# A change to a kernel

A Trainium2 kernel in Tile. Each change is traced through the code before it is run; then its result is given, and at the end why.

## The inputs

From the reference program:

~~~python
D_MODEL = 1024
BATCH = 1
SEQ = 256
DEPTH = 1
SB_HEADS = 8
SB_HEAD_DIM = 64
SB_WIDTH = SB_HEADS * SB_HEAD_DIM
DIFF_HEADS = 4
DIFF_HEAD_DIM = 64
DIFF_V_DIM = 2 * DIFF_HEAD_DIM
DIFF_QK_WIDTH = DIFF_HEADS * 2 * DIFF_HEAD_DIM
DIFF_V_WIDTH = DIFF_HEADS * DIFF_V_DIM
N_BRANCHES = 2
IN_WIDTH = 3 * SB_WIDTH + 2 * DIFF_QK_WIDTH + DIFF_V_WIDTH + N_BRANCHES * D_MODEL
Q_BLOCK = 128
N_EXPERTS = 32
TOP_K = 4
D_EXPERT = D_MODEL
SWIGLU_LIMIT = 7.0
SWIGLU_ALPHA = 1.702
RMS_EPS = 1e-6
N_MOD = 6
kernel_name = 'hybrid_sb_diffattn_moe_block'
_drawn_inputs = setup_inputs
def setup_inputs(seed: int = 0) -> dict:
    key = jax.random.key(seed)
    ks = jax.random.split(key, 24)
    D = D_MODEL
    L = DEPTH
    def nrm(k, shape, std):
        return jax.random.normal(k, shape, jnp.float32) * std
    return {
        'x': nrm(ks[0], (BATCH, SEQ, D), 1.0),
        'c': nrm(ks[1], (BATCH, D), 1.0),
        'w_mod': nrm(ks[2], (L, D, N_MOD * D), 0.5 * D ** -0.5),
        'b_mod': nrm(ks[3], (L, N_MOD * D), 0.01),
        'g_pre_mix': 1.0 + nrm(ks[4], (L, D), 0.05),
        'g_post_mix': 1.0 + nrm(ks[5], (L, D), 0.05),
        'w_in': nrm(ks[6], (L, D, IN_WIDTH), D ** -0.5),
        'lambda_q1': nrm(ks[7], (L, DIFF_HEAD_DIM), 0.1),
        'lambda_k1': nrm(ks[8], (L, DIFF_HEAD_DIM), 0.1),
        'lambda_q2': nrm(ks[9], (L, DIFF_HEAD_DIM), 0.1),
        'lambda_k2': nrm(ks[10], (L, DIFF_HEAD_DIM), 0.1),
        'g_subln': 1.0 + nrm(ks[11], (L, DIFF_V_DIM), 0.05),
        'w_branch_sb': nrm(ks[12], (L, SB_WIDTH, D), SB_WIDTH ** -0.5),
        'w_branch_diff': nrm(ks[13], (L, DIFF_V_WIDTH, D), DIFF_V_WIDTH ** -0.5),
        'w_out': nrm(ks[14], (L, D, D), D ** -0.5),
        'g_pre_ffn': 1.0 + nrm(ks[15], (L, D), 0.05),
        'g_post_ffn': 1.0 + nrm(ks[16], (L, D), 0.05),
        'w_router': nrm(ks[17], (L, D, N_EXPERTS), D ** -0.5),
        'b_router': nrm(ks[18], (L, N_EXPERTS), 0.01),
        'w_gate_up': nrm(ks[19], (L, N_EXPERTS, D, 2 * D_EXPERT), D ** -0.5),
        'b_gate_up': nrm(ks[20], (L, N_EXPERTS, 2 * D_EXPERT), 0.01),
        'w_down': nrm(ks[21], (L, N_EXPERTS, D_EXPERT, D), D_EXPERT ** -0.5),
        'b_down': nrm(ks[22], (L, N_EXPERTS, D), 0.01),
    }
def setup_inputs(seed=0):
    import zlib
    import numpy as np
    out = dict(_drawn_inputs(seed))
    spreads = {}
    factors = {'lambda_k1': 200.0,
     'lambda_q2': 8.0,
     'lambda_k2': 8.0,
     'g_post_ffn': 4.062,
     'b_router': 2.814,
     'b_gate_up': 8.0,
     'b_down': 8.0,
     'lambda_q1': 64.0}
    for name, (base, spread) in spreads.items():
        noise = np.random.default_rng([zlib.crc32(name.encode()), seed]).standard_normal(out[name].shape)
        drawn = base * np.exp(spread * noise) if base else spread * noise
        out[name] = __import__('jax').numpy.asarray(drawn.astype(out[name].dtype))
    for name, factor in factors.items():
        out[name] = (out[name] * factor).astype(out[name].dtype)
    return out
~~~

## The kernel

This version passes the check below. Parts that the changes do not touch are left out, as marked.

~~~python
from contextlib import ExitStack
import concourse.bass as bass
import concourse.tile as tile
from concourse import mybir
from concourse._compat import with_exitstack
FT = mybir.dt.float32
FR = mybir.dt.float32r
I32 = mybir.dt.int32
U32 = mybir.dt.uint32
AF = mybir.ActivationFunctionType
OP = mybir.AluOpType
AX = mybir.AxisListType
PSUM = bass.MemoryType.PSUM
D = 1024
S = 256
NK = D // 128
E = 32
TOPK = 4
EPS = 1e-6
LAM_INIT = 0.2
N_SPLIT = 2
EXP_LN = "natural_log_exp_and_others"
N_LATE = 6
CHUNKS = ((64, 32), (96, 32), (128, 64), (192, 64))
class Slots:
    def __init__(self, nc):
        self.nc = nc
        self.items = []
        self.queue = {}
        self.gone = set()
        self.pools = {}
        self.tiles = {}
        self.issued = 0
    def occupant(self, name, slot):
        self.queue.setdefault(slot, []).append(name)
    def add(self, src, shape, slot, pieces=1):
        self.items.append((src, shape, slot, pieces))
        self.occupant(len(self.items) - 1, slot)
        return len(self.items) - 1
    def ready(self, name, slot):
        q = self.queue[slot]
        at = q.index(name)
        return slot in self.pools and all(o in self.gone for o in q[:at])
    def pump(self):
        while self.issued < len(self.items):
            src, shape, slot, pieces = self.items[self.issued]
            if not self.ready(self.issued, slot):
                return
            t = self.pools[slot].tile([128] + list(shape), FT, name=f"w{slot}", tag=f"w{slot}")
            n = shape[0] // pieces
            for i in range(pieces):
                self.nc.sync.dma_start(t[:, i * n:(i + 1) * n], src[:, i * n:(i + 1) * n])
            self.tiles[self.issued] = t
            self.issued += 1
    def again(self, i, slot):
        src, shape, _, _ = self.items[i]
        self.tiles[i] = self.pools[slot].tile([128] + list(shape), FT, name=f"w{slot}", tag=f"w{slot}")
        self.nc.sync.dma_start(self.tiles[i], src)
    def data(self, name, slot, shape, dt=FT):
        assert self.ready(name, slot), name
        return self.pools[slot].tile(shape, dt, name=name, tag=f"w{slot}")
    def done(self, *names):
        self.gone.update(names)
        self.pump()
    def get(self, i):
        return self.tiles[i]
@with_exitstack
def hybrid_layer(ctx: ExitStack, tc: tile.TileContext, x, c, w_mod, b_mod, g_pre_mix, g_post_mix,
# ... lines 69 to 73 left out
    W = Slots(nc)
    def rows_of(src, q, n):
        return src[q * n * 128:(q + 1) * n * 128].rearrange("(k p) f -> p k f", p=128)
    def mod_item(g, q, slot):
        c0, width = MODS[g]
        n = 4096 // width
        i_mod.setdefault(g, []).append(W.add(rows_of(w_mod[0, :, c0:c0 + width], q, n), (n, width), slot,
                                             2 if g == "a" and q == 3 else 1))
    MODS = {"a": (0, 2048), "g": (2048, 1024), "h": (3072, 1024), "s": (4096, 1024), "f": (5120, 1024)}
    i_mod, i_win = {}, []
# ... lines 84 to 88 left out
    for g in range(10):
        if g in between:
            mod_item(*between[g], 1 if g % 2 else 3)
        i_win.append(W.add(w_in[0, :, g * 512:(g + 1) * 512].rearrange("(k p) f -> p k f", p=128), (8, 512),
                           win_slot[g], 4 if g == 0 else 1))
    for name, slot in (("sb", 4), ("df", 5), ("gt", 6), ("yT", 7)):
        W.occupant(name, slot)
# ... lines 96 to 100 left out
    def moe_slot():
        return order[(len(W.items) - i_moe) % len(order)]
    i_gu, i_dn = {}, {}
    for j in range(E + 1):
        if j < E:
            i_gu[j] = [W.add(rows_of(w_gate_up[0, j], q, 2), (2, 2048), moe_slot()) for q in range(4)]
        if j > 0:
            i_dn[j - 1] = [W.add(rows_of(w_down[0, j - 1], q, 4), (4, D), moe_slot(), 4 if j == E and q else 1)
                           for q in range(2)]
    early = ctx.enter_context(tc.tile_pool(name="early", bufs=1))
    for slot in range(8):
        W.pools[slot] = early
    keep = ctx.enter_context(tc.tile_pool(name="keep", bufs=1))
    small = ctx.enter_context(tc.tile_pool(name="small", bufs=2))
    nc.scalar.preload_act_table_set(EXP_LN)
    rows = keep.tile([89, 128], FT, name="rows")
# ... lines 117 to 124 left out
    xt = keep.tile([128, 2, D], FT, name="xt")
    nc.sync.dma_start(xt, x[0].rearrange("(t p) d -> p t d", p=128))
    W.pump()
    ident = keep.tile([128, 128], FT, name="ident")
# ... lines 129 to 131 left out
    ones = keep.tile([128, 128], FT, name="ones")
    nc.vector.memset(ones, 1.0)
    eps = keep.tile([128, 1], FT, name="eps")
    nc.vector.memset(eps, EPS)
    iota = keep.tile([128, S], FT, name="iota")
    nc.gpsimd.iota(iota, pattern=[[1, S]], base=0, channel_multiplier=0, allow_small_or_imprecise_dtypes=True)
    cols = keep.tile([128, 89], FT, name="cols")
    modc = keep.tile([128, 48], FT, name="modc")
    af = keep.tile([128, NK], FT, name="af")
    bcol = keep.tile([128, E * 16], FT, name="bcol")
    br = keep.tile([128, E], FT, name="br")
    nc.gpsimd.dma_start(br, bass.AP(tensor=b_router.tensor, offset=b_router.offset, ap=[[0, 128], [1, E]]))
    ggf = keep.tile([128, NK], FT, name="ggf")
    comb = keep.tile([128, 2, E], FT, name="comb")
    rank = keep.tile([128, 2, E], FT, name="rank")
    cnt = keep.tile([1, 2, E + 1], I32, name="cnt")
    rs = keep.tile([128, 2], FT, name="rs")
    m8 = keep.tile([128, 2, 8], FT, name="m8")
    oh = keep.tile([128, 2, TOPK, E], FT, name="oh")
    msk = keep.tile([128, 2, E], FT, name="msk")
    def col(name, n=NK):
        return cols[:, cuts[name]:cuts[name] + n]
    state_act = {}
    def rstd_of(ssum, n, name, w=1):
        r = small.tile([128, w], FT, name=name + "_r")
        nc.scalar.activation(r, ssum, AF.Ln, bias=eps, scale=1.0 / n)
        state_act["exp"] = nc.scalar.activation(r, r, AF.Exp, scale=-0.5)
        return r
    class Mod:
        def __init__(self, g, psp, sbp, mtag, ptag, stag):
            self.g, self.psp, self.sbp, self.ptag, self.stag = g, psp, sbp, ptag, stag
            self.c0, self.width = MODS[g]
            self.w = self.width // 4
            self.ps = psp.tile([128, self.w], FT, name="ps_mod", tag=mtag)
        def step(self, q):
            n = 4096 // self.width
            wt = W.get(i_mod[self.g][q])
            for kk in range(n):
                k = q * n + kk
                for s in range(4):
                    mm(self.ps[32 * s:32 * s + 32, :], cact[:, k, :], wt[:, kk, self.w * s:self.w * (s + 1)],
                       start=(k == 0), stop=(k == NK - 1), skip_group_check=True)
            W.done(i_mod[self.g][q])
        def spread(self, k):
            wt = W.get(i_mod[self.g][k // 4])[:, k % 4, :]
            if k == 0:
                self.acc = self.sbp.tile([128, self.width], FT, name="mod_acc", tag="macc", bufs=1)
                nc.vector.tensor_scalar(self.acc, wt, sg[:, k:k + 1], None, op0=OP.mult)
            else:
                nc.vector.scalar_tensor_tensor(self.acc, wt, sg[:, k:k + 1], self.acc, op0=OP.mult, op1=OP.add)
            if k % 4 == 3:
                W.done(i_mod[self.g][k // 4])
        def gather_spread(self):
            for s in range(4):
                mm(self.ps[32 * s:32 * s + 32, :], ones[:, :32], self.acc[:, self.w * s:self.w * (s + 1)],
                   start=True, stop=True, skip_group_check=True)
            self.finish()
        def finish(self):
            rw = self.sbp.tile([128, self.w], FT, name="mod_rows", tag=self.stag)
            nc.vector.tensor_copy(rw, self.ps)
            nj = self.w // 128
            pt = self.psp.tile([128, nj, 128], FT, name="ps_modt", tag=self.ptag)
# ... lines 194 to 201 left out
    def mod(m):
        return modc[:, 8 * m:8 * m + 8]
    def bcast_row(dst, colt, psp, ptag):
        for h in range(2):
            pb = psp.tile([128, 4, 128], FT, name="ps_bc", tag=ptag)
            for j in range(4):
                k = 4 * h + j
                nc.tensor.transpose(pb[:, j, :], colt[:, k:k + 1].to_broadcast([128, 128]), ident)
            nc.vector.tensor_copy(dst[h], pb.rearrange("p a b -> p (a b)"))
    left = ExitStack()
    mq = left.enter_context(tc.tile_pool(name="mixl", bufs=1))
    def close_left():
        left.close()
        W.pools[8] = W.pools[9] = ctx.enter_context(tc.tile_pool(name="late", bufs=1))
        W.pump()
    with tc.tile_pool(name="mix", bufs=1, side="right") as mp, \
            tc.tile_pool(name="work", bufs=3, side="right") as wk, \
            tc.tile_pool(name="psp", bufs=3, space=PSUM) as psp, tc.tile_pool(name="psa", bufs=4, space=PSUM) as psa, \
            tc.tile_pool(name="psm", bufs=1, space=PSUM) as psm:
        def proj_ps(shape, name):
            return psp.tile(shape, FT, name=name, tag="p")
        def att_ps(shape, name):
            return psa.tile(shape, FT, name=name, tag="a")
        def wk3(shape, name, dt=FT):
            return wk.tile(shape, dt, name=name, tag="tc", bufs=3)
        cact = mp.tile([128, NK, 32], FT, name="cact")
        wra = mp.tile([128, NK, E], FT, name="wra")
        cst = mp.tile([128, E], FT, name="cst")
        sumi = mp.tile([128, E], FT, name="sumi")
        nc.vector.tensor_reduce(sumi, ident.rearrange("p (s e) -> p e s", e=E), AX.X, OP.add)
        wr = mp.tile([128, NK, E], FT, name="wr")
        nc.gpsimd.dma_start(wr, w_router[0].rearrange("(k p) e -> p k e", p=128))
        nuinc = mp.tile([128, 128], FT, name="nuinc")
# ... lines 235 to 237 left out
        nones = mp.tile([128, 128], FT, name="nones")
        nc.vector.memset(nones, -1.0)
        dist = mp.tile([128, 384], FT, name="dist")
# ... lines 241 to 247 left out
        lv = mp.tile([128, 4, 64], FT, name="lv")
        for i, src in enumerate((lambda_q1, lambda_k1, lambda_q2, lambda_k2)):
            nc.gpsimd.dma_start(lv[:, i, :], bass.AP(tensor=src.tensor, offset=src.offset, ap=[[0, 128], [1, 64]]))
        pc = psm.tile([128, 128], FT, name="ps_c", tag="m")
        nc.tensor.transpose(pc[:, :89], rows, ident[:89, :89])
        nc.vector.tensor_copy(cols, pc[:, :89])
        sg = mp.tile([128, NK], FT, name="sg")
# ... lines 255 to 260 left out
        for t in range(2):
            ss = small.tile([128, 1], FT, name="ss")
# ... lines 263 to 273 left out
        W.done("y1")
        ma = Mod("a", psm, wk, "m", "m", "tc")
        for q in range(4):
            ma.step(q)
        ma.finish()
        am = mp.tile([128, NK], FT, name="am")
        nc.vector.scalar_tensor_tensor(am, mod(1), 1.0, col("g_pre_mix"), op0=OP.add, op1=OP.mult)
        hT = mq.tile([128, 2, NK, S], FR, name="hT", tag="hT")
# ... lines 282 to 287 left out
        def split(w):
            hi = mq.tile(list(w.shape), FR, name="whi", tag="wh", bufs=N_SPLIT)
            lo = mq.tile(list(w.shape), FR, name="wlo", tag="wl", bufs=N_SPLIT)
            nc.scalar.copy(hi, w)
            nc.vector.tensor_tensor(lo, w, hi.bitcast(FT), op=OP.subtract)
            return hi, lo
        def passes(w_pair, x_pair):
            return ((w_pair[0], x_pair[0]), (w_pair[0], x_pair[1]), (w_pair[1], x_pair[0]))
# ... lines 296 to 300 left out
        def split_ahead(n):
            while state["next"] < len(quarters) and len(ready) < n:
# ... lines 303 to 309 left out
                elif kind == "br":
                    w = wt[:, :, 256 * q:256 * q + 256]
                else:
                    w = wt[:, q // 2 * 2:q // 2 * 2 + 2, 512 * (q % 2):512 * (q % 2) + 512]
                ready.append(split(w))
# ... lines 315 to 317 left out
        def next_quarter():
            split_ahead(N_SPLIT)
            return ready.pop(0)
# ... lines 321 to 348 left out
        def to(dst, scale=None):
            def evac(f0, ps):
                if f0:
                    nc.vector.tensor_scalar(dst[:, f0:f0 + 2, :], ps, scale or 1.0, None, op0=OP.mult)
                else:
                    nc.scalar.activation(dst[:, f0:f0 + 2, :], ps, AF.Copy, scale=scale or 1.0)
            return evac
        data = {}
        def unit(u):
# ... lines 358 to 369 left out
            if g < 6:
                d = data["sb" if g < 3 else "df"][g % 3]
                if g % 3 == 2:
                    unit_V(g, q, d)
                else:
                    unit_T(g, q, to(d, None if g % 3 else 0.125))
            else:
                unit_T(g, q, to(data["gt"][:, 4 * (g - 6):4 * (g - 5), :]))
        sbt = {}
        def diagonal(t):
            dg = t.rearrange("p (a b) -> p a b", b=128)[:, 0:3:2, :]
            nc.gpsimd.affine_select(out=dg, in_=dg, pattern=[[0, 2], [1, 128]], compare_op=OP.is_gt, fill=0.0,
                                    base=0, channel_multiplier=-1)
        def sb_z(hp):
# ... lines 384 to 391 left out
            for s in range(2):
                ab = wk.tile([128, 384], FT, name="ab", tag="ta", bufs=4)
# ... lines 394 to 396 left out
                rm = wk.tile([128, 384], FT, name="rm", tag="tb", bufs=2)
                nc.vector.scalar_tensor_tensor(rm, pzs[s], 0.0, ab, op0=OP.max, op1=OP.add)
                diagonal(rm)
                rms.append(rm)
            sbt[hp] = (pzs, rms)
        def sb_c(hp):
            pzs, rms = sbt[hp]
            aTs = []
            for pz, rm in zip(pzs, rms):
                mm(pz, nuinc, rm, start=False, stop=False, skip_group_check=True)
                mm(pz[:, 128:256], nones, rm[:, 256:384], start=False, stop=True, skip_group_check=True)
                aT = wk3([128, 384], "aT")
                nc.scalar.activation(aT, pz, AF.Exp)
                diagonal(aT)
                aTs.append(aT)
            sbt[hp] = aTs
# ... lines 413 to 426 left out
        lp = mp.tile([128, 2, 64], FT, name="lp")
        nc.vector.tensor_tensor(lp, lv[:, 0:4:2, :], lv[:, 1:4:2, :], op=OP.mult)
        ls = mp.tile([128, 2], FT, name="ls")
        nc.vector.tensor_reduce(ls, lp, AX.X, OP.add)
        nc.scalar.activation(ls, ls, AF.Exp)
        lam = mp.tile([128, 1], FT, name="lam")
        nc.vector.tensor_tensor(lam, ls[:, 0:1], ls[:, 1:2], op=OP.subtract)
        nc.vector.tensor_scalar(lam, lam, LAM_INIT, None, op0=OP.add)
        gsub = mp.tile([128, 1], FT, name="gsub")
# ... lines 436 to 438 left out
        def df_z(h):
            qd, kd, _ = data["df"]
            slope = 2.0 ** (-2.0 * (h + 1))
            mx = small.tile([128, 2, 2], FT, name="mx")
            sm = small.tile([128, 2, 2], FT, name="sm")
# ... lines 444 to 449 left out
            for s in range(2):
                z = wk.tile([128, 384], FT, name="z", tag="ta", bufs=4)
                nc.vector.scalar_tensor_tensor(z, dist, slope, pzs[s], op0=OP.mult, op1=OP.add)
                for qb in range(2):
                    nc.vector.tensor_reduce(mx[:, s, qb:qb + 1], z[:, cut[qb]], AX.X, OP.max, negate=True)
                for qb in range(2):
                    nc.scalar.activation(z[:, cut[qb]], z[:, cut[qb]], AF.Exp, bias=mx[:, s, qb:qb + 1],
# ... lines 457 to 465 left out
        def df_o(h):
# ... lines 467 to 471 left out
            wT = wk.tile([128, 384], FT, name="wT", tag="tb", bufs=2)
# ... lines 473 to 479 left out
            sd = small.tile([128, 2], FT, name="sd")
# ... lines 481 to 483 left out
            for qb in range(2):
                nc.vector.tensor_scalar(od[:, qb, :], po[:, qb, :], r[:, qb:qb + 1], None, op0=OP.mult)
            dft[h] = od
            if h == 3:
                W.done("df")
        def df_t(h):
            od = dft[h]
            yd = data["yd"]
            pt = att_ps([128, S], "ps_ot")
            for qb in range(2):
                nc.tensor.transpose(pt[:, qb * 128:(qb + 1) * 128], od[:, qb, :], ident)
            nc.vector.tensor_scalar(yd[0][:, h, :], pt, gsub, None, op0=OP.mult)
            nc.vector.scalar_tensor_tensor(yd[1][:, h, :], pt, gsub, yd[0][:, h, :].bitcast(FT), op0=OP.mult,
                                           op1=OP.subtract)
        mods = {}
        def mod_step(g, k):
            if k == 0:
                mods[g] = Mod(g, psm, wk, "m", "m", "tc")
            mods[g].spread(k)
        def mod_part(g, q):
            if q == 0:
                mods[g] = Mod(g, psm, wk, "m", "m", "tc")
            mods[g].step(q)
            if q == 1:
                mods[g].finish()
        def mod_end(g):
            mods[g].gather_spread()
        def preload_exp_ln():
            nc.scalar.preload_act_table_set(EXP_LN)
        after = {}
        for u, f, *a in ((11, sb_z, 0), (12, sb_z, 1), (13, sb_c, 0), (14, sb_o, 0), (15, sb_c, 1), (16, sb_z, 2),
                         (16, sb_o, 1), (18, sb_c, 2), (18, sb_z, 3), (19, sb_o, 2), (20, sb_c, 3), (22, sb_o, 3),
                         (23, df_z, 0), (25, df_z, 1), (26, df_o, 0), (28, df_t, 0), (28, df_o, 1), (29, df_z, 2),
                         (31, df_t, 1), (31, df_z, 3), (32, df_o, 2), (34, df_o, 3), (35, df_t, 2), (37, df_t, 3)):
            after.setdefault(u, []).append((f, a))
        for i in range(16):
            after.setdefault(6 + i, []).append((mod_step, ("gh"[i // 8], i % 8)))
            if i % 8 == 7:
                after.setdefault(8 + i, []).append((mod_end, ("gh"[i // 8],)))
        for i in range(4):
            after.setdefault(25 + 3 * i, []).append((mod_part, ("sf"[i // 2], i % 2)))
        for u in range(40):
            unit(u)
            for f, a in after.get(u, []):
                f(*a)
        gt, ys, yd = data["gt"], data["ys"], data["yd"]
        with tc.issue_after(state_act["exp"].ins):
            for h in range(4):
                last = nc.scalar.activation(gt[:, 4 * h:4 * h + 4, :], gt[:, 4 * h:4 * h + 4, :], AF.Sigmoid)
        with tc.issue_after(last.ins):
            preload_exp_ln()
        gtm = [wk.tile([128, 512], FT, name="gtm", tag="ta", bufs=4) for _ in range(2)]
        ggm = mp.tile([128, NK], FT, name="ggm")
        nc.vector.tensor_tensor(ggm, mod(2), col("g_post_mix"), op=OP.mult)
        bcast_row(gtm, ggm, psa, "a")
        nc.vector.scalar_tensor_tensor(af, mod(4), 1.0, col("g_pre_ffn"), op0=OP.add, op1=OP.mult)
        nc.vector.tensor_tensor(wra, wr, af[:, :, None].to_broadcast([128, NK, E]), op=OP.mult)
        pcn = att_ps([128, E], "ps_cn")
        for k in range(NK):
            mm(pcn, mod(3)[:, k:k + 1].to_broadcast([128, 128]), wr[:, k, :], start=(k == 0), stop=(k == NK - 1))
        nc.vector.tensor_tensor(cst, pcn, br, op=OP.add)
        bg = wk3([128, 4, 128], "bg")
        nc.gpsimd.dma_start(bg, b_gate_up[0].rearrange("e (f p) -> (e f) p", p=128)
                            .rearrange("(j r) p -> r j p", r=128))
        pb = att_ps([128, 4, 128], "ps_bg")
        for j in range(4):
            nc.tensor.transpose(pb[:, j, :], bg[:, j, :], ident)
        nc.vector.tensor_copy(bcol, pb.rearrange("p a b -> p (a b)"))
        mg = mq.tile([128, 2, NK, S], FR, name="mg", tag="hT")
        for i2 in range(4):
            i0 = 2 * i2
            for b, y in enumerate((ys, yd)):
                wp = next_quarter()
                ps = proj_ps([128, 2, S], "ps_b")
                for a in range(2):
                    for k in range(4):
                        for i, (w, v) in enumerate(passes(wp, y)):
                            mm(ps[:, a, :], w[:, k, a * 128:(a + 1) * 128], v[:, k, :],
                               start=(k == 0 and i == 0), stop=(k == 3 and i == 2))
                g = gt[:, 8 * b + i0:8 * b + i0 + 2, :]
                nc.vector.tensor_tensor(g, ps, g, op=OP.mult)
            g0 = gt[:, i0:i0 + 2, :]
            nc.vector.tensor_tensor(g0, g0, g, op=OP.add)
            nc.scalar.copy(mg[:, 0, i0:i0 + 2, :], g0)
            nc.vector.tensor_tensor(mg[:, 1, i0:i0 + 2, :], g0, mg[:, 0, i0:i0 + 2, :].bitcast(FT), op=OP.subtract)
        W.done("gt", "yT")
        nc.vector.tensor_tensor(ggf, mod(5), col("g_post_ffn"), op=OP.mult)
        pso, pqs, xTs, tms, sss = {}, {}, {}, {}, {}
        pr = psm.tile([128, 2, E], FT, name="ps_r", tag="m")
        def out_unit(k2, h):
            if k2 == 0:
                for t in range(2):
                    pso[t, h] = att_ps([128, 512], "ps_out")
            wp = next_quarter()
            for t in range(2):
                for kk in range(2):
                    k = 2 * k2 + kk
                    for i, (w, a) in enumerate(passes(wp, (0, 1))):
                        mm(pso[t, h], mg[:, a, k, t * 128:(t + 1) * 128], w[:, kk, :],
                           start=(k == 0 and i == 0), stop=(k == NK - 1 and i == 2), skip_group_check=True)
        ss1 = small.tile([128, 2, 2], FT, name="ss1")
        ss2 = small.tile([128, 2, 2], FT, name="ss2")
        def out_half(t, h):
            if h == 0 and t:
                both = wk.tile([128, 2, 512], FT, name="tm2", tag="macc", bufs=1)
                tms[t, 0], tms[t, 1] = both[:, 0, :], both[:, 1, :]
            elif not t:
                tms[t, h] = wk.tile([128, 512], FT, name="tm", tag="ta", bufs=4)
            sq = wk3([128, 512], "sq")
            nc.scalar.activation(sq, pso[t, h], AF.Square, accum_out=ss1[:, h, t:t + 1])
            nc.vector.tensor_tensor(tms[t, h], pso[t, h], gtm[h], op=OP.mult)
        def total_rstd(ss, dst):
            st = small.tile([128, 2], FT, name="st")
            nc.vector.tensor_tensor(st, ss[:, 0, :], ss[:, 1, :], op=OP.add)
            nc.scalar.activation(dst, st, AF.Ln, bias=eps, scale=1.0 / D)
            nc.scalar.activation(dst, dst, AF.Exp, scale=-0.5)
        ro = small.tile([128, 2], FT, name="ro")
        def new_x(t, h):
            hs = slice(h * 512, (h + 1) * 512)
            nc.vector.scalar_tensor_tensor(xt[:, t, hs], tms[t, h], ro[:, t:t + 1], xt[:, t, hs], op0=OP.mult,
                                           op1=OP.add)
            sq = wk3([128, 512], "sqx")
            nc.scalar.activation(sq, xt[:, t, hs], AF.Square, accum_out=ss2[:, h, t:t + 1])
        def route_T(t, h):
            px = proj_ps([128, 4, 128], "ps_x1")
            for j in range(4):
                k = 4 * h + j
                nc.tensor.transpose(px[:, j, :], xt[:, t, k * 128:(k + 1) * 128], ident)
            xTs[t, h] = wk3([128, 4, 128], "xT")
            if h:
                nc.scalar.copy(xTs[t, h], px)
            else:
                nc.vector.tensor_copy(xTs[t, h], px)
        def route_mm(t, h):
            if h == 0:
                pqs[t] = proj_ps([128, 128], "ps_q")
            for s in range(4):
                mm(pqs[t][32 * s:32 * s + 32, :], wra[:, 4 * h + s, :], xTs[t, h][:, s, :], start=(h == 0),
                   stop=(h == 1), skip_group_check=True)
        def route_top(t):
            lq = wk3([128, 128], "lq")
            nc.vector.tensor_copy(lq, pqs[t])
            pl = proj_ps([128, E], "ps_l")
            mm(pl, lq, sumi, start=True, stop=True)
            lg = small.tile([128, E], FT, name="lg")
            nc.vector.scalar_tensor_tensor(lg, pl, rs[:, t:t + 1], cst, op0=OP.mult, op1=OP.add)
            ix = small.tile([128, 8], U32, name="ix")
            nc.vector.max(m8[:, t, :], lg)
            nc.vector.max_index(ix, m8[:, t, :], lg)
            ixf = small.tile([128, TOPK], FT, name="ixf")
            nc.vector.tensor_copy(ixf, ix[:, :TOPK])
            nc.vector.tensor_tensor(oh[:, t], iota[:, None, :E].to_broadcast([128, TOPK, E]),
                                    ixf[:, :, None].to_broadcast([128, TOPK, E]), op=OP.is_equal)
            nc.vector.tensor_reduce(msk[:, t, :], oh[:, t].rearrange("p j e -> p e j"), AX.X, OP.add)
        def route_rank(t):
            for i in range(t + 1):
                mm(pr[:, t, :], ones, msk[:, i, :], start=(i == 0), stop=False)
            mm(pr[:, t, :], nuinc, msk[:, t, :], start=False, stop=True)
            nc.vector.scalar_tensor_tensor(rank[:, t, :], pr[:, t, :], 1.0, msk[:, t, :], op0=OP.add, op1=OP.mult)
            nc.vector.tensor_scalar(rank[:, t, :], rank[:, t, :], -1.0, None, op0=OP.add)
        for k2 in range(4):
            for h in range(2):
                out_unit(k2, h)
                if k2 == 3:
                    for t in range(2):
                        out_half(t, h)
        close_left()
        total_rstd(ss1, ro)
        for t in range(2):
            for h in range(2):
                new_x(t, h)
                route_T(t, h)
                route_mm(t, h)
        total_rstd(ss2, rs)
        for t in range(2):
            route_top(t)
            route_rank(t)
    bf = mod(3)
    mk = ctx.enter_context(tc.tile_pool(name="moe", bufs=1, side="right"))
    wk = ctx.enter_context(tc.tile_pool(name="ework", bufs=1, side="right"))
    dram = ctx.enter_context(tc.tile_pool(name="dram", bufs=1, space=bass.MemoryType.DRAM))
    aov = mk.tile([128, 256], FT, name="aov")
    aov_far = dram.tile([128, 1280], FT, name="aov_far")
    rp = mk
    bd = wk.tile([2 * E, 512], FT, name="bd", tag="guo")
    for h in range(2):
        nc.gpsimd.dma_start(bd[h * E:(h + 1) * E, :], b_down[0, :, h * 512:(h + 1) * 512])
    psy = ctx.enter_context(tc.tile_pool(name="psy", bufs=1, space=PSUM))
    pst = ctx.enter_context(tc.tile_pool(name="pst", bufs=2, space=PSUM))
    yps = [[psy.tile([128, 512], FT, name=f"y{t}{h}") for h in range(2)] for t in range(2)]
    def counts_and_weights():
        pn = pst.tile([1, E], FT, name="ps_n", tag="t")
        for t in range(2):
            mm(pn, ones[:, 0:1], msk[:, t, :], start=(t == 0), stop=(t == 1))
        cf = rp.tile([1, E + 2], FT, name="cf")
        nc.vector.memset(cf, 0.0)
        nc.vector.tensor_copy(cf[:, 1:E + 1], pn)
        nc.vector.tensor_copy(cnt[:, 0, :], cf[:, 1:E + 2])
        nc.vector.tensor_reduce(cf[:, E + 1:E + 2], cf[:, 1:1 + N_LATE], AX.X, OP.max)
        nc.vector.memset(cf[:, 1:1 + N_LATE], 0.0)
        nc.vector.tensor_tensor(cnt[:, 1, :], cf[:, 0:E + 1], cf[:, 1:E + 2], op=OP.max)
        pw = rp.tile([128, 2, TOPK], FT, name="pw")
        ng = rp.tile([128, 2], FT, name="ng")
        nc.vector.tensor_scalar(ng, m8[:, :, 0], -1.0, None, op0=OP.mult)
        sm4 = rp.tile([128, 2], FT, name="sm4")
        for t in range(2):
            nc.scalar.activation(pw[:, t, :], m8[:, t, :TOPK], AF.Exp, bias=ng[:, t:t + 1], accum_out=sm4[:, t:t + 1])
        nc.vector.reciprocal(sm4, sm4)
        nc.vector.tensor_tensor(pw, pw, sm4[:, :, None].to_broadcast([128, 2, TOPK]), op=OP.mult)
        for t in range(2):
            nc.vector.tensor_tensor(oh[:, t], oh[:, t], pw[:, t, :, None].to_broadcast([128, TOPK, E]), op=OP.mult)
            nc.vector.tensor_reduce(comb[:, t, :], oh[:, t].rearrange("p j e -> p e j"), AX.X, OP.add)
    psg = ctx.enter_context(tc.tile_pool(name="psg", bufs=1, space=PSUM))
    def modulated(dst, src, k):
        if k % 2:
            nc.scalar.activation(dst, src, AF.Identity, bias=bf[:, k:k + 1], scale=af[:, k:k + 1])
        else:
            nc.vector.tensor_scalar(dst, src, af[:, k:k + 1], bf[:, k:k + 1], op0=OP.mult, op1=OP.add)
    def gather(experts, s0, C, tag):
        n = len(experts)
        p = wk.tile([128, 2, n, C], FT, name="p", tag="p")
        for t in range(2):
            for i, e in enumerate(experts):
                nc.vector.tensor_scalar(p[:, t, i, :], iota[:, s0:s0 + C], rank[:, t, e:e + 1], rs[:, t:t + 1],
                                        op0=OP.is_equal, op1=OP.mult)
        xe = wk.tile([128, NK, n, C], FT, name="xe", tag=tag)
        w = 2 if n * C > 128 else 4
        for k0 in range(0, NK, w):
            px = pst.tile([128, w, n * C], FT, name="ps_x", tag="t")
            for j in range(w):
                for t in range(2):
                    mm(px[:, j, :], xt[:, t, (k0 + j) * 128:(k0 + j + 1) * 128],
                       p[:, t].rearrange("p a b -> p (a b)"), start=(t == 0), stop=(t == 1))
            for j in range(w):
                k = k0 + j
                modulated(xe[:, k].rearrange("p a b -> p (a b)"), px[:, j, :], k)
        return xe
    def scatter_rows(e, s0, tag, bufs, C=64):
        n = 128 // C
        pw = wk.tile([128, 2, n, C], FT, name="pwt", tag="pwt")
        for t in range(2):
            nc.vector.tensor_scalar(pw[:, t], iota[:, None, s0:s0 + C].to_broadcast([128, n, C]),
                                    rank[:, t, e:e + 1], comb[:, t, e:e + 1], op0=OP.is_equal, op1=OP.mult)
        pp = pst.tile([128, S], FT, name="ps_s", tag="t")
        for t in range(2):
            nc.tensor.transpose(pp[:, t * 128:(t + 1) * 128], pw[:, t].rearrange("p a b -> p (a b)"), ident)
        st = wk.tile([128, S], FT, name="st_e", tag=tag, bufs=bufs)
        nc.scalar.copy(st, pp)
        return st
    def up_mm(e, C, xe, release=False):
        n = 128 // C
        nb = 4 // n
        pg = psg.tile([128, nb, 512], FT, name="ps_g", tag="g")
        for k in range(NK):
            wt = W.get(i_gu[e][k // 2])
            for b in range(nb):
                for s in range(n):
                    c0 = s * nb * 512 + b * 512
                    mm(pg[s * C:(s + 1) * C, b, :], xe[:, k, :], wt[:, k % 2, c0:c0 + 512],
                       start=(k == 0), stop=(k == NK - 1), skip_group_check=True)
            if release and k % 2:
                W.done(i_gu[e][k // 2])
        return pg
    def up_out(pg, b, tag, bufs):
        gu = wk.tile([128, 512], FT, name="gu", tag=tag, bufs=bufs)
        if b % 2:
            nc.vector.tensor_copy(gu, pg[:, b, :])
        else:
            nc.scalar.copy(gu, pg[:, b, :])
        return gu
    def up_act(e, C, b, gu, act):
        pt = pst.tile([128, 4, 128], FT, name="ps_t", tag="t")
        for j in range(4):
            nc.tensor.transpose(pt[:, j, :], gu[:, j * 128:(j + 1) * 128], ident)
        gate = wk.tile([128, 4, 64], FT, name="gate", tag="gate")
        up = wk.tile([128, 4, 64], FT, name="up", tag="up")
        sig = act[:, 4 * b:4 * b + 4, :]
        for m, dst in enumerate((gate, up)):
            b0 = e * 16 + 8 * m
            if C == 64:
                nc.vector.tensor_tensor(dst, pt[:, :, 64 * m:64 * m + 64],
                                        bcol[:, b0 + 4 * b:b0 + 4 * b + 4, None].to_broadcast([128, 4, 64]),
                                        op=OP.add)
            else:
                bias = bcol[:, b0:b0 + 8].rearrange("p (s j) -> p j s", j=4)
                nc.vector.tensor_tensor(dst.rearrange("p j (s c) -> p j s c", c=C),
                                        pt[:, :, 64 * m:64 * m + 64].rearrange("p j (s c) -> p j s c", c=C),
                                        bias[:, :, :, None].to_broadcast([128, 4, 2, C]), op=OP.add)
        nc.vector.tensor_scalar(gate, gate, 7.0, None, op0=OP.min)
        nc.scalar.activation(sig, gate, AF.Sigmoid, scale=1.702)
        nc.vector.tensor_scalar(up, up, 7.0, -7.0, op0=OP.min, op1=OP.max)
        nc.vector.scalar_tensor_tensor(up, up, 1.0, gate, op0=OP.add, op1=OP.mult)
        nc.vector.tensor_tensor(sig, sig, up, op=OP.mult)
    def down_32(e, act, tag):
        pd = pst.tile([128, 512], FT, name="ps_d", tag="t")
        for k in range(NK):
            wt = W.get(i_dn[e][k // 4])
            a = act[:, k % 4, (k // 4) * 32:(k // 4) * 32 + 32]
            for h in range(2):
                c0 = 64 * h + 32 * (k % 2)
                mm(pd[c0:c0 + 32, :], a, wt[:, k % 4, h * 512:(h + 1) * 512], start=(k < 2), stop=(k >= NK - 2),
                   skip_group_check=True)
        dn = wk.tile([128, 512], FT, name="dn", tag=tag)
        nc.vector.tensor_copy(dn, pd)
        return dn
    def down(e, C, act, tag, release=False):
        nj = C // 8
        pd = pst.tile([128, 512], FT, name="ps_d", tag="t")
        for k in range(NK):
            wt = W.get(i_dn[e][k // 4])
            a = act[:, k % nj, (k // nj) * C:(k // nj) * C + C]
            for h in range(2):
                mm(pd[64 * h:64 * h + C, :], a, wt[:, k % 4, h * 512:(h + 1) * 512],
                   start=(k == 0), stop=(k == NK - 1), skip_group_check=True)
            if release and k % 4 == 3:
                W.done(i_dn[e][k // 4])
        dn = wk.tile([128, 512], FT, name="dn", tag=tag)
        if e < E - 1:
            nc.vector.tensor_copy(dn, pd)
        else:
            state_act["down"] = nc.scalar.copy(dn, pd)
        return dn
    def more_scatter(e, i, a):
        s0, C = CHUNKS[i]
        st = scatter_rows(e, s0, "so", 1, C)
        scatter(down(e, C, a, "guo") if C == 64 else down_32(e, a, "guo"), st)
    def scatter(dn, st, first=False):
        for t in range(2):
            for h in range(2):
                mm(yps[t][h], st[64 * h:64 * h + 64, t * 128:(t + 1) * 128], dn[64 * h:64 * h + 64, :],
                   start=first, stop=False, skip_group_check=True)
    def scatter_bias():
        c2 = wk.tile([128, 2, 2, E], FT, name="c2", tag="pwt")
        nc.vector.tensor_copy(c2, comb[:, :, None, :].to_broadcast([128, 2, 2, E]))
        pct = pst.tile([2 * E, S], FT, name="ps_ct", tag="t")
        for t in range(2):
            nc.tensor.transpose(pct[:, t * 128:(t + 1) * 128], c2[:, t].rearrange("p a e -> p (a e)"), ident)
        ct = wk.tile([2 * E, S], FT, name="ct", tag="so")
        nc.vector.tensor_copy(ct, pct)
        for t in range(2):
            for h in range(2):
                mm(yps[t][h], ct[h * E:(h + 1) * E, t * 128:(t + 1) * 128], bd[h * E:(h + 1) * E, :], start=False,
                   stop=False, skip_group_check=True)
    def chunk_act(i, write):
        s0, C = CHUNKS[i]
        if i == 0:
            return aov.rearrange("p (j m) -> p j m", m=64), None
        a = wk.tile([128, C // 8, 64], FT, name="ao", tag="xo")
        far = aov_far[:, (s0 - 96) * 8:(s0 - 96 + C) * 8].rearrange("p (j m) -> p j m", m=64)
        if not write:
            nc.scalar.dma_start(a, far)
        return a, far
    def more_down(e, i, count):
        s0, C = CHUNKS[i]
        with tc.If(count > s0):
            more_scatter(e, i, chunk_act(i, False)[0])
            if i + 1 < len(CHUNKS):
                more_down(e, i + 1, count)
    def more_up(e, i, count):
        s0, C = CHUNKS[i]
        with tc.If(count > s0):
            xo = gather([e], s0, C, "xo")[:, :, 0, :] if i else pairs[e // 2][:, :, e % 2, 64:96]
            pg = up_mm(e, C, xo)
            a, far = chunk_act(i, True)
            for b in range(C // 32):
                up_act(e, C, b, up_out(pg, b, "guo", 1), a)
            if far is not None:
                nc.scalar.dma_start(far, a)
            if i + 1 < len(CHUNKS):
                more_up(e, i + 1, count)
    def all_more(e, i, count):
        s0, C = CHUNKS[i]
        with tc.If(count > s0):
            if i == 0:
                for q in range(4):
                    W.again(i_gu[e][q], redo_slots[q])
                for q in range(2):
                    W.again(i_dn[e][q], redo_slots[4 + q])
            pg = up_mm(e, C, gather([e], s0, C, "xo")[:, :, 0, :])
            a = wk.tile([128, C // 8, 64], FT, name="ao", tag="xo")
            for b in range(C // 32):
                up_act(e, C, b, up_out(pg, b, "guo", 1), a)
            more_scatter(e, i, a)
            if i + 1 < len(CHUNKS):
                all_more(e, i + 1, count)
    def load_count(i, j):
        return nc.values_load(cnt[0:1, i, j:j + 1], min_val=0, max_val=S)
    last = [W.items[k][2] for k in i_dn[E - 1]]
    redo_slots = [i for i in order if i not in last]
    pairs, acts, sts, dns = {}, {}, {}, {}
    def gather_pair(j):
        pairs[j // 2] = gather([j, j + 1], 0, 64 if j < N_LATE else 96, "xe")
    for j in range(E):
        if j % 2 == 0:
            gather_pair(j)
        pg = up_mm(j, 64, pairs[j // 2][:, :, j % 2, 0:64], j < N_LATE)
        gus = [up_out(pg, b, "gu", 2) for b in range(2)]
        if j == 0:
            counts_and_weights()
        if j >= 2:
            scatter(dns[j - 2], sts[j - 2], j == 2)
        if j == 3:
            scatter_bias()
        if j:
            dns[j - 1] = down(j - 1, 64, acts[j - 1], "dn", j <= N_LATE)
        acts[j] = wk.tile([128, 8, 64], FT, name="act", tag="act", bufs=2)
        for b in range(2):
            up_act(j, 64, b, gus[b], acts[j])
        sts[j] = scatter_rows(j, 0, "st_e", 2)
        if j >= N_LATE:
            with tc.If(load_count(1, j) > 64):
                if j > N_LATE:
                    more_down(j - 1, 0, load_count(0, j - 1))
                more_up(j, 0, load_count(0, j))
        W.done(*(i_gu[j] if j >= N_LATE else []), *(i_dn[j - 1] if j > N_LATE else []))
    scatter(dns[E - 2], sts[E - 2])
    gtf = wk.tile([128, 2, 512], FT, name="gtf", tag="xe")
    gtf = [gtf[:, h, :] for h in range(2)]
    bcast_row(gtf, ggf, pst, "t")
    with tc.If(load_count(1, E) > 64):
        more_down(E - 1, 0, load_count(0, E - 1))
        for e in range(N_LATE):
            all_more(e, 0, load_count(0, e))
    dns[E - 1] = down(E - 1, 64, acts[E - 1], "dn")
    with tc.issue_after(state_act["down"].ins):
        nc.scalar.preload_act_table_set(EXP_LN)
    scatter(dns[E - 1], sts[E - 1])
    for t in range(2):
        ss = small.tile([128, 2], FT, name="sso")
        tmp, sq = (W.pools[i].tile([128, 2, 512], FT, name="fin", tag=f"w{i}") for i in redo_slots[2 * t:2 * t + 2])
        for h in range(2):
            nc.scalar.activation(sq[:, h, :], yps[t][h], AF.Square, accum_out=ss[:, h:h + 1])
            nc.vector.tensor_tensor(tmp[:, h, :], yps[t][h], gtf[h], op=OP.mult)
        sa = small.tile([128, 1], FT, name="sa")
        nc.vector.tensor_tensor(sa, ss[:, 0:1], ss[:, 1:2], op=OP.add)
        r = rstd_of(sa, D, "rz")
        for h in range(2):
            hs = slice(h * 512, (h + 1) * 512)
            nc.vector.scalar_tensor_tensor(tmp[:, h, :], tmp[:, h, :], r, xt[:, t, hs], op0=OP.mult, op1=OP.add)
            eng = nc.sync if h else nc.scalar
            eng.dma_start(out[0, t * 128:(t + 1) * 128, hs], tmp[:, h, :])
_INS = ['x', 'c', 'w_mod', 'b_mod', 'g_pre_mix', 'g_post_mix', 'w_in', 'lambda_q1', 'lambda_k1', 'lambda_q2',
        'lambda_k2', 'g_subln', 'w_branch_sb', 'w_branch_diff', 'w_out', 'g_pre_ffn', 'g_post_ffn', 'w_router',
        'b_router', 'w_gate_up', 'b_gate_up', 'w_down', 'b_down']
_OUTS = [((1, S, D), 'float32')]
def kernel(**inputs):
    import numpy as _np
    import concourse.bacc as _bacc
    import concourse.tile as _tile
    from concourse import mybir as _mybir
    from concourse.bass_utils import run_bass_kernel_spmd as _run
    nc = _bacc.Bacc("TRN2", target_bir_lowering=False, num_devices=1)
    arrays, args = {}, []
    for name in _INS:
        a = _np.ascontiguousarray(inputs[name])
        arrays[f"in_{name}_dram"] = a
        args.append(nc.dram_tensor(f"in_{name}_dram", a.shape, _mybir.dt.from_np(a.dtype), kind="ExternalInput").ap())
    for i, (shape, dtype) in enumerate(_OUTS):
        dt = _mybir.dt.from_np(_np.dtype(dtype))
        args.append(nc.dram_tensor(f"out_{i}_dram", shape, dt, kind="ExternalOutput").ap())
    with _tile.TileContext(nc) as tc:
        hybrid_layer(tc, *args)
    r = _run(nc, [arrays], core_ids=[0])
    got = tuple(r.results[0][f"out_{i}_dram"] for i in range(len(_OUTS)))
    return got[0]
~~~

## The check

Each version is built for the chip and then run in the instruction-level simulator with its race detector on. The run must end, and the outputs must be finite and agree with the reference within bounds. A version can fail by a data race, a semaphore race, a deadlock, NaN or inf, wrong values, a read of memory that it has not written, or a refusal by the build. The simulator fills memory that was never written with NaN and refuses most reads of bytes that still belong to an earlier tile. Tile gives a tile its slot at its first write; tiles of one tag take their slots in the order in which the code first writes them, while other ready work may be reordered; a deadlock over slots is found when the kernel is built.

## Change 1, to the kernel above

~~~diff
--- before.py
+++ after.py
@@ -870,40 +870,45 @@
         return nc.values_load(cnt[0:1, i, j:j + 1], min_val=0, max_val=S)
     last = [W.items[k][2] for k in i_dn[E - 1]]
     redo_slots = [i for i in order if i not in last]
-    pairs, acts, sts, dns = {}, {}, {}, {}
+    pairs, gus, acts, sts, dns = {}, {}, {}, {}, {}
     def gather_pair(j):
         pairs[j // 2] = gather([j, j + 1], 0, 64 if j < N_LATE else 96, "xe")
+    def activate(j):
+        acts[j] = wk.tile([128, 8, 64], FT, name="act", tag="act")
+        for b in range(2):
+            up_act(j, 64, b, gus[j][b], acts[j])
     for j in range(E):
-        if j % 2 == 0:
-            gather_pair(j)
-        pg = up_mm(j, 64, pairs[j // 2][:, :, j % 2, 0:64], j < N_LATE)
-        gus = [up_out(pg, b, "gu", 2) for b in range(2)]
-        if j == 0:
-            counts_and_weights()
         if j >= 2:
             scatter(dns[j - 2], sts[j - 2], j == 2)
         if j == 3:
             scatter_bias()
+        if j % 2 == 0:
+            gather_pair(j)
         if j:
+            activate(j - 1)
+        pg = up_mm(j, 64, pairs[j // 2][:, :, j % 2, 0:64], j < N_LATE)
+        gus[j] = [up_out(pg, b, "gu", 2) for b in range(2)]
+        if j == 0:
+            counts_and_weights()
+        else:
+            sts[j - 1] = scatter_rows(j - 1, 0, "st_e", 2)
             dns[j - 1] = down(j - 1, 64, acts[j - 1], "dn", j <= N_LATE)
-        acts[j] = wk.tile([128, 8, 64], FT, name="act", tag="act", bufs=2)
-        for b in range(2):
-            up_act(j, 64, b, gus[b], acts[j])
-        sts[j] = scatter_rows(j, 0, "st_e", 2)
         if j >= N_LATE:
             with tc.If(load_count(1, j) > 64):
                 if j > N_LATE:
                     more_down(j - 1, 0, load_count(0, j - 1))
                 more_up(j, 0, load_count(0, j))
         W.done(*(i_gu[j] if j >= N_LATE else []), *(i_dn[j - 1] if j > N_LATE else []))
+    with tc.If(load_count(1, E) > 64):
+        more_down(E - 1, 0, load_count(0, E - 1))
+        for e in range(N_LATE):
+            all_more(e, 0, load_count(0, e))
+    activate(E - 1)
     scatter(dns[E - 2], sts[E - 2])
     gtf = wk.tile([128, 2, 512], FT, name="gtf", tag="xe")
     gtf = [gtf[:, h, :] for h in range(2)]
     bcast_row(gtf, ggf, pst, "t")
-    with tc.If(load_count(1, E) > 64):
-        more_down(E - 1, 0, load_count(0, E - 1))
-        for e in range(N_LATE):
-            all_more(e, 0, load_count(0, e))
+    sts[E - 1] = scatter_rows(E - 1, 0, "st_e", 2)
     dns[E - 1] = down(E - 1, 64, acts[E - 1], "dn")
     with tc.issue_after(state_act["down"].ins):
         nc.scalar.preload_act_table_set(EXP_LN)
~~~

### Trace

1. The diff is one hunk in the expert loop and its tail.
- `gus` becomes a dict; new `activate(j)` allocates `act` (tag "act", `bufs=2` dropped, so the pool's `bufs=1`) and calls `up_act` twice.
- `scatter(dns[j-2], sts[j-2])` and `scatter_bias()` move to the head of the trip: `yps` banks, tags "dn", "st_e", "pwt", "so", PSUM tag "t".
- `gather_pair(j)` follows, then `activate(j-1)`, `up_mm(j)`, `up_out`: tags "xe", "p", "gu" (2 slots), "g", "gate", "up".
- `scatter_rows` for expert j-1 moves to trip j, before `down(j-1)`: tags "pwt", "st_e" (2 slots), "t".
- Tail: the last `tc.If` moves ahead of `activate(31)`, `scatter(dns[30])`, `bcast_row`; `sts[31]` is built after them.

2. Tag "act", one slot. Can `acts[j]` be written while `acts[j-1]` still has a later reader? Trip 1: `activate(0)` writes `acts[0]`, `down(0)` reads it in the same trip. Trip 2: `activate(1)` writes after that. Trip 31: `activate(30)`, `down(30)`. Tail: `activate(31)`, then `down(31)`. The overflow chunks use `aov` or tag "xo", never "act". Each tile's only reader precedes the next tile's first write, so one slot suffices. SBUF use falls by 8·64·4 = 2048 bytes per partition.

3. Tag "gu", two slots. Trip j writes `gus[j][0]` and `gus[j][1]` in `up_out`; both are read by the transposes of `activate(j)` in trip j+1, which stands before `up_out` of j+1. At most two tiles are live. They now live across the `tc.If` of trip j; inside it `up_out(pg, b, "guo", 1)` takes tag "guo". No allocation of "gu" inside a conditional block. `gus[31]` lives across both the trip-31 block and the moved tail block, and `all_more` also uses "guo".

4. Tag "g", `psg` one slot. `pg` of trip j is read by both `up_out` calls directly after `up_mm`, before the conditional whose `up_mm(e, C, xo)` takes the tag again. Nothing is held.

5. Tag "dn", one slot. Trip 1 writes `dns[0]`; trip 2 opens with `scatter(dns[0], sts[0], True)` and only later writes `dns[1]`. Trip 31: `scatter(dns[29])`, then `dns[30]`. Tail: `scatter(dns[30])` precedes `dns[31] = down(...)`. `dns[30]` stays live across two conditionals, where `more_scatter` passes "guo". The slot is always read out before the next write.

6. Tag "st_e", two slots. `sts[j-1]` is written in trip j and read at the head of trip j+1, before `sts[j]` is written. One live at a time. `sts[30]`, written in trip 31, is read in the tail before `sts[31]`; `sts[31]` is written before `scatter(dns[31], sts[31])`. Every key read has been set: `sts[0]` in trip 1's `else`, read in trip 2. Conditionals use "so".

7. Who writes `comb` and `cnt` before the moved reads? `counts_and_weights()` stays in trip 0. The first `scatter_rows` is now in trip 1, `scatter_bias` in trip 3, the first `load_count` in trip 6. `rank` and `bcol` come from before the loop. All written first.

8. Accumulation in `yps`. `start=first` is set at j == 2, the first matmul to each of the four banks, over all 128 partitions and 512 columns. `scatter_bias` (`start=False`) follows at j == 3, the earliest `more_scatter` at trip 7. The Trainium skill's page "PSUM — Partial Sum Buffer" states that a matmul without `first_mm` adds where the bit is set, and that matmuls complete in program order. So moving the tail block ahead of `scatter(dns[30])` only reorders additions. Each `yps[t][h]` keeps its own operand rows `64*h:64*h+64`; the bias matmul into `yps[t][1]` uses rows 32:64 and is now adjacent on TensorE to scatter matmuls using rows 64:128. Does that give two row tiles in one bank at once? The printed order scatter(j==3) then `scatter_bias` was adjacent before as well, and the bias matmuls wait for `ct`, which comes from transposes issued after the scatter and a VectorE copy. That dependency separates them.

9. Tag "guo", one slot, first held by `bd`. `bd` is read by `scatter_bias` at trip 3; the next "guo" tile is written in trip 6's conditional. Closed by order.

10. Tag "xe", one slot. `gather_pair(j)` at even j writes a new pair after `up_mm(j-1)` and `more_up(j-1)` of the previous trip, the last readers. `activate(j-1)` reads `gus`, not `pairs`. `gtf` takes "xe" after trip 31; the tail block uses "xo" in `all_more`, and `more_down` reads `aov`. Free.

11. PSUM tag "t", two slots. Trip order: `px` tiles, two `pt` of `activate`, `pp`, `pd`. Each tile is copied out inside its own function. In `activate`, `pt` for b = 1 is read after "gate" and "up" of b = 0 are released by their VectorE and ScalarE readers, which depend on nothing later. Banks stay 4 + 2 + 2 = 8.

12. Weight slots. Does the order of `W.get` and `W.done` change? Before: `up_mm(j)` with release for j < 6, `down(j-1)` with release for j <= 6, the conditional, the closing `W.done`. After: the same sequence with the same flags. `activate` and `scatter_rows` call neither. In the tail `more_down(31)`, `all_more`, `down(31)` keep their order; `redo_slots` excludes the slots of `i_dn[31]`, so `W.again` leaves them for `down(31)`. `activate(31)` needs no weights, so overwriting the slots of `i_gu[31]` does no harm. The definition of `order` is left out; the diff does not touch it.

13. Overflow pairing. `more_up(j, 0)` writes `aov` in trip j and `more_down(j)` reads it in trip j+1 ahead of `more_up(j+1)`. For expert 31, the reader is the tail block, now directly after trip 31's block, with only `W.done` between and no items left to pump. `cnt[:, 1, 32]` is the maximum of expert 31's count and the early experts' maximum, unchanged. Tags "gate", "up", "p", "pwt" are used inside conditionals; none is live at entry, since `gather_pair`, `activate(j-1)` and `scatter_rows(j-1)` complete their reads earlier in program order.

14. Activation tables. Trip 0 runs `AF.Exp` before the first `AF.Sigmoid` in trip 1, and the final `preload_act_table_set(EXP_LN)` is issued after the copy in `down(31)`, which depends on `acts[31]` and so on the last sigmoid. No new operand or engine appears.

15. Weighing. Every tag has its readers ahead of the next first write, the weight schedule and accumulation flags are unchanged, and space shrinks. The riskiest new access is the write of `acts[j]` into a single "act" slot; it is closed by `dns[j - 1] = down(j - 1, 64, acts[j - 1], ...)` standing in the trip before `activate(j)`. Next is `gus[j]` living across conditional blocks, closed by the tag "guo" inside them. The forecast is a pass.

Verdict before the run: it passes the check (chance of passing: 88 in 100).

### Result

The version passed the check.

## Why change 1 passed

A near version deadlocked:

~~~text
DeadlockException: Deadlock detected!
Tile w6_19592 (needed by I-19587, BassTileConditionalBlock from kernel.py::857) is waiting for a slot of tag 'w6' (without tag= or offset=, a tile's tag is its name) of pool 'early' (bufs=1); all of that tag's slots are held by w6_18168.
If the tiles on a line above must be live at the same time, raise bufs= for their tag or give some of them another tag.
  line 950, in kernel: with _tile.TileContext(nc) as tc:
~~~

From that version to this one:

~~~diff
--- before.py
+++ after.py
@@ -682,6 +682,5 @@
         nc.vector.tensor_reduce(cf[:, E + 1:E + 2], cf[:, 1:1 + N_LATE], AX.X, OP.max)
         nc.vector.memset(cf[:, 1:1 + N_LATE], 0.0)
-        nc.vector.tensor_tensor(cnt[:, 1, :E], cf[:, 0:E], cf[:, 1:E + 1], op=OP.max)
-        nc.vector.tensor_reduce(cnt[:, 1, E - 1:E], cf[:, E - 1:E + 2], AX.X, OP.max)
+        nc.vector.tensor_tensor(cnt[:, 1, :], cf[:, 0:E + 1], cf[:, 1:E + 2], op=OP.max)
         pw = rp.tile([128, 2, TOPK], FT, name="pw")
         ng = rp.tile([128, 2], FT, name="ng")
@@ -900,9 +899,9 @@
                     more_down(j - 1, 0, load_count(0, j - 1))
                 more_up(j, 0, load_count(0, j))
-                if j == E - 1:
-                    more_down(j, 0, load_count(0, j))
-                    for e in range(N_LATE):
-                        all_more(e, 0, load_count(0, e))
         W.done(*(i_gu[j] if j >= N_LATE else []), *(i_dn[j - 1] if j > N_LATE else []))
+    with tc.If(load_count(1, E) > 64):
+        more_down(E - 1, 0, load_count(0, E - 1))
+        for e in range(N_LATE):
+            all_more(e, 0, load_count(0, e))
     activate(E - 1)
     scatter(dns[E - 2], sts[E - 2])
~~~

The change reorders writes and reads of the small tags and moves the last `tc.If`. By the code, each tag's readers precede its next first write: "act" has one slot, and `down(j - 1, 64, acts[j - 1], ...)` stands in the trip before `activate(j)`.

The most fragile place is the moved block. `all_more` calls `W.again`, which allocates new tiles on the one-slot tags `w{slot}` of `redo_slots`. The deciding rule fits the message: a conditional block is scheduled as one unit, and neither it nor a block nested in it can wait inside for a slot held by an older tile, written before the block, that the block reads. The near version nested `all_more` under `if j == E - 1:` inside trip 31's block. The message shows `w6_19592`, needed by the conditional block I-19587, waiting for tag 'w6' (`bufs=1`) held by `w6_18168`. Counted from the hunk headers, line 857 of that version is `with tc.If(count > s0):` in `all_more`, nested in trip 31's block. Outside the slots of `i_dn[31]`, the only older weight tiles that the outer block reads are those of `i_gu[31]`, in `more_up`, and of `i_dn[30]`, in `more_down(j - 1, ...)`, so the holder is one of these. Which one depends on `order`, which is left out.

Here `with tc.If(load_count(1, E) > 64):` opens a separate block after trip 31's. It reads only `i_dn[31]` of the older weight tiles, and `redo_slots = [i for i in order if i not in last]` excludes those slots. A chip run: not run.

The trace in hindsight. Step 12 decided it: weight order unchanged, `redo_slots` sparing `i_dn[31]`. It credited "`activate(31)` needs no weights", but missed that the tail block must stay separate from trip 31's block, which the near deadlock shows.

Step 8 is right that scatter(j==3) and `scatter_bias` were adjacent before as well and that the bias matmuls wait for `ct`. Its "That dependency separates them" is not shown: the transposes that feed `ct` do not depend on the scatter, and ready work may be reordered, so they may run ahead of it. What the code does show is that the change leaves this pair of calls in the order of the passing kernel.

Step 12's exclusion of the slots of `i_dn[31]` follows from the printed `redo_slots` line, whatever the left-out `order` holds. The build settles that tiles of "gu" and "dn" may live across conditional blocks.

To carry over. When a conditional block that allocates on a one-slot tag is moved or merged, list the tiles holding those slots and check that none is still read inside the same block or after it.
